# A change to a kernel

A Trainium2 kernel in raw Bass. Each change is traced through the code before it is run; then its result is given, and at the end why.

## The inputs

From the reference program:

~~~python
D_MODEL = 1024
BATCH = 1
SEQ = 1024
DEPTH = 2
ML_HEADS = 4
ML_DK = 64
ML_DV = 128
ML_CHUNK = 64
CONV_K = 4
GLA_HEADS = 4
GLA_DK = 64
GLA_DV = 128
GLA_CHUNK = 64
GLA_LOWRANK = 16
GLA_TAU = 16.0
ML_QK_W = ML_HEADS * ML_DK
ML_V_W = ML_HEADS * ML_DV
GLA_QK_W = GLA_HEADS * GLA_DK
GLA_V_W = GLA_HEADS * GLA_DV
AB_SPLITS = (2 * ML_QK_W, ML_V_W, ML_V_W, ML_HEADS, ML_HEADS, GLA_QK_W, GLA_QK_W, GLA_V_W, GLA_V_W, GLA_LOWRANK)
AB_IN = sum(AB_SPLITS)
AB_OUT = ML_V_W + GLA_V_W
SWA_Q_HEADS = 16
SWA_KV_HEADS = 2
SWA_HEAD_DIM = 64
SWA_GROUP = SWA_Q_HEADS // SWA_KV_HEADS
WINDOW = 128
ROT_DIM = SWA_HEAD_DIM // 4
ROPE_THETA = 500000.0
QKV_W = (SWA_Q_HEADS + 2 * SWA_KV_HEADS) * SWA_HEAD_DIM
N_GROUPS = 4
EXPERTS_PER_GROUP = 8
N_EXPERTS = N_GROUPS * EXPERTS_PER_GROUP
TOP_K = 2
D_FF_EXPERT = 512
MOE_BLOCK = 128
EPS = 1e-6
kernel_name = "hybrid_mlstm_gla_swa_hmoe"
F32 = jnp.float32
~~~

The reference program's inputs, by name, type and shape:

~~~text
x: float32 [1, 1024, 1024]
positions: int32 [1, 1024]
mix_norm: float32 [2, 1024]
ffn_norm: float32 [2, 1024]
final_norm: float32 [1024]
ab_w_in: float32 [1, 1024, 3096]
ab_conv_w: float32 [1, 4, 512]
ab_conv_b: float32 [1, 512]
ml_igate_b: float32 [1, 4]
ml_fgate_b: float32 [1, 4]
ml_head_norm: float32 [1, 512]
gla_w_lr_up: float32 [1, 16, 256]
gla_gate_b: float32 [1, 256]
gla_head_norm: float32 [1, 512]
ab_w_out: float32 [1, 1024, 1024]
swa_w_qkv: float32 [1, 1024, 1280]
swa_b_qkv: float32 [1, 1280]
swa_sinks: float32 [1, 16]
swa_w_o: float32 [1, 1024, 1024]
swa_b_o: float32 [1, 1024]
router_group_w: float32 [2, 1024, 4]
router_group_b: float32 [2, 4]
router_expert_w: float32 [2, 1024, 32]
router_expert_b: float32 [2, 32]
expert_w_gate: float32 [2, 32, 1024, 512]
expert_w_up: float32 [2, 32, 1024, 512]
expert_w_down: float32 [2, 32, 512, 1024]
~~~

## The kernel

This version passes the check below. Parts that the changes do not touch are left out, as marked.

~~~python
from contextlib import ExitStack
import concourse.bass as bass
from concourse import mybir
F32 = mybir.dt.float32
F32R = mybir.dt.float32r
I32 = mybir.dt.int32
U32 = mybir.dt.uint32
ALU = mybir.AluOpType
ACT = mybir.ActivationFunctionType
AX = mybir.AxisListType
ds = bass.ds
P = 128
BANK = 512
EPS = 1e-6
NEG = -1e30
ML_HEADS, GLA_HEADS, DK, DV = 4, 4, 64, 128
CONV_K = 4
LOWRANK = 16
# ... lines 19 to 23 left out
N_GROUPS, PER_GROUP, TOP_K = 4, 8, 2
N_EXPERTS = N_GROUPS * PER_GROUP
def bc(ap, axis, n):
    a = ap.unsqueeze(axis)
    shape = list(a.shape)
    shape[axis] = n
    return a.broadcast_to(shape)
class Memory:
# ... lines 32 to 41 left out
    def sb(self, name, shape, dtype=F32):
        return self.ctx.enter_context(self.nc.sbuf_tensor(f"{self.prefix}_{name}", shape, dtype))
    def ps(self, name, shape, dtype=F32):
        return self.ctx.enter_context(self.nc.psum_tensor(f"{self.prefix}_{name}", shape, dtype))
    def sem(self, name):
        self.sems.append(self.nc.alloc_semaphore(f"{self.prefix}_{name}"))
# ... lines 48 to 50 left out
def broadcast_row(dram_row, n):
    return dram_row.rearrange("(a n) -> a n", a=1).broadcast_to([n, dram_row.shape[0]])
# ... lines 53 to 103 stand in the diff
    else:
        last = v.tensor_tensor(R.before[:, t % 4], R.before[:, (t - 1) % 4].bitcast(F32), R.both[:, (t - 1) % 4].bitcast(F32), ALU.add)
    return last
def rank_tokens(mm, c, R, logits, t, ranks):
    mm(ranks, c["tri_strict"][:], R.both[:, t % 4], start=True, stop=False)
    return mm(ranks, c["ones_exact"][:], R.before[:, t % 4], start=False, stop=True)
def take_ranks(v, R, t, ranks):
    return v.tensor_tensor(R.work, R.hot[:, t % 2], bc(ranks, 1, 2), ALU.mult)
def mark_slots(v, dve, c, R, t):
# ... lines 113 to 159 stand in the diff
class FirstExpert:
    def __init__(self, mem, layer):
        self.hi_ready = mem.sem(f"first{layer}_hi_ready")
        self.gathered = [mem.sem(f"first{layer}_gathered{j}") for j in range(2)]
    def place(self, nc, layer, keeper):
# ... lines 165 to 174 left out
def experts(nc, keeper, c, A, layer, R, logits, weight, u_rows, y_rows, raw, raw_ready, over, after, ahead):
    E, UNITS, RAW, SPLIT = N_EXPERTS, 12, len(raw), 4
# ... lines 177 to 180 left out
    with ExitStack() as ctx:
        mem = Memory(nc, ctx, f"exp{layer}", keeper)
# ... lines 183 to 192 left out
        (last_hi, last_lo), hot = split_tensor(mem, "last", [P, 1024]), mem.sb("hot", [P, 8, P], F32R)
        hid_hi, hid_lo = split_tensor(mem, "hid", [P, 4, P])
        silu, hid = mem.sb("silu", [P, BANK]), mem.sb("hid", [P, BANK])
        rows_u, rows_y = R.rows_u, R.rows_y
        g_top, g_sum, g_shift, top = mem.sb("g_top", [P, 8]), mem.sb("g_sum", [P, 8]), mem.sb("g_shift", [P, 8, 4]), mem.sb("top", [P, 2, 8])
        late, w_last, token, tokens, w_slot = mem.sb("late", [P, 2, 8]), mem.sb("w_last", [P, 8]), mem.sb("token", [P, 1]), mem.sb("tokens", [P, 8]), mem.sb("w_slot", [P, 1])
# ... lines 199 to 217 left out
        def sync(sp):
            def load(unit, src):
                s = raw_slot(unit)
                sp.wait_ge(lo_ready[split_slot((0, unit[1] - RAW))], lo_count((unit[0], unit[1] - RAW)))
                dst = raw[s][:].rearrange("p (k n) -> p k n", k=src.shape[1])
                sp.dma_start(dst, src).then_inc(raw_ready[s], 16)
# ... lines 224 to 281 left out
                    last = nc.tensor.transpose(x_turned[:, k], x_rows[j][:, k * P:(k + 1) * P], c["ident"][:])
# ... lines 283 to 311 left out
                    last = nc.tensor.transpose(hid_turned[:, k], hid[:, k * P:(k + 1) * P], c["ident"][:])
# ... lines 313 to 322 left out
                nc.tensor.transpose(x_turned[:, k % 4], c["ident"][:], c["ident"][:])
# ... lines 324 to 326 left out
                    last = nc.tensor.transpose(x_turned[:, k], x_rows[0][:, k * P:(k + 1) * P], c["ident"][:])
# ... lines 328 to 350 left out
                nc.tensor.transpose(x_turned[:, k % 4], c["ident"][:], c["ident"][:])
            down_of(E - 1, (last_pair, 6))
        def scalar(act):
# ... lines 354 to 374 left out
            nc.scalar.activation(top[:, 1], top[:, 1], ACT.Exp).then_inc(powered, 1)
            for half, (turned, done) in enumerate(((first_turned, first_hi), (x_turned_s, x_hi_s))):
                act.wait_ge(turned, 1)
# ... lines 378 to 413 left out
        def vector(dve):
# ... lines 415 to 417 left out
            def make_lo(unit):
                dve.wait_ge(hi_ready, number(unit) + 1)
                hi, lo = split[split_slot(unit)]
                nc.vector.tensor_tensor(lo[:], raw[raw_slot(unit)][:], hi[:].bitcast(F32), ALU.subtract).then_inc(lo_ready[split_slot(unit)], 1)
            def x_low(e):
                dve.wait_ge(x_hi_s, e + 1)
                nc.vector.tensor_tensor(x_lo[:], x_turned[:], x_hi[:].bitcast(F32), ALU.subtract).then_inc(x_cols_s, 1)
# ... lines 425 to 429 left out
            def hid_low(e):
                dve.wait_ge(hid_hi_s, e + 1)
                nc.vector.tensor_tensor(hid_lo[:], hid_turned[:], hid_hi[:].bitcast(F32), ALU.subtract).then_inc(hid_cols_s, 1)
# ... lines 433 to 439 stand in the diff
            make_lo((-1, 9))
            for half, (made, done) in enumerate(((first_hi, first_lo), (x_hi_s, x_cols_s))):
                part = slice(4 * half, 4 * half + 4)
                dve.wait_ge(made, 1)
                v.tensor_tensor(x_lo[:, part], x_turned[:, part], x_hi[:, part].bitcast(F32), ALU.subtract).then_inc(done, 1)
# ... lines 445 to 457 left out
            v.tensor_scalar(tokens[:], c["limits"][:, 0:8], -1.0, token[:], ALU.mult, ALU.add)
# ... lines 459 to 464 left out
                v.tensor_tensor(last_parts[:].rearrange("p (t n) -> p t n", t=8), bc(c["ident"][:], 1, 8), bc(w_last[:], 2, P), ALU.mult)\
# ... lines 466 to 476 left out
                v.tensor_scalar(hot[:, t], c["iota"][:], tokens[:, t:t + 1], None, ALU.is_equal)
            if weighted:
                dve.wait_ge(spread, 1)
                dve.drain()
                v.tensor_tensor(last_parts[:], hot[:].bitcast(F32).rearrange("p t n -> p (t n)"), y_out[:], ALU.mult).then_inc(y_copied, 1)
# ... lines 482 to 525 left out
    X = Stage()
    X.sync, X.gpsimd, X.tensor, X.scalar, X.vector = sync, gpsimd, tensor, scalar, vector
    X.w_last, X.multiply_last, X.until_last_rows, X.until_rows_stored, X.until_all_stored, X.until_last_unit, X.until_slot_read = (
        w_last, multiply_last, until_last_rows, until_rows_stored, until_all_stored, until_last_unit, until_slot_read)
    return X
def experts_over(nc, keeper, c, A, layer, R, u_rows, y_rows):
# ... lines 532 to 536 left out
        mem = Memory(nc, ctx, f"over{layer}", keeper)
# ... lines 538 to 591 left out
                    last = nc.tensor.transpose(x_turned[:, k], x_rows[:, k * P:(k + 1) * P], c["ident"][:])
# ... lines 593 to 601 left out
                    last = nc.tensor.transpose(hid_turned[:, k], hid[:, k * P:(k + 1) * P], c["ident"][:])
# ... lines 603 to 629 left out
    X = Stage()
    X.sync, X.gpsimd, X.tensor, X.scalar, X.vector = sync, gpsimd, tensor, scalar, vector
    return X
def load_first_units(sp, A, layer, raw, raw_ready, slots=range(6)):
    for m, (name, e) in enumerate((("expert_w_gate", 0), ("expert_w_up", 0), ("expert_w_gate", 1))):
        src = A[name][layer, e].rearrange("(p a k) n -> a p k n", p=P, a=2)
        for half in range(2):
# ... lines 637 to 639 left out
            sp.dma_start(raw[s][:].rearrange("p (k n) -> p k n", k=4), src[half]).then_inc(raw_ready[s], 16)
# ... lines 641 to 667 left out
def make_constants(nc, mem, A):
    c = {}
    for name, shape, dt in (
        ("ident", [P, P], F32), ("tri", [P, P], F32), ("tri_strict", [P, P], F32R), ("ones_exact", [P, P], F32R),
# ... lines 672 to 681 stand in the diff
    params = [("mix_gain0", A["mix_norm"][0], 8), ("mix_gain1", A["mix_norm"][1], 8), ("ml_gain", A["ml_head_norm"][0], 4), ("gla_gain", A["gla_head_norm"][0], 4),
              ("conv_b", A["ab_conv_b"][0], 4)] + [(f"conv_w{j}", A["ab_conv_w"][0, j], 4) for j in range(CONV_K)]
# ... lines 684 to 690 stand in the diff
        at += n
    loads = [
        (c["gate_bias"][:, 0:4], broadcast_row(A["ml_igate_b"][0], P)),
        (c["gate_bias"][:, 4:8], broadcast_row(A["ml_fgate_b"][0], P)),
        (c["sinks"][:], broadcast_row(A["swa_sinks"][0], P)),
        (c["lr_up"][0:LOWRANK, :], A["gla_w_lr_up"][0]),
        (c["lr_up"][LR_LOW:LR_LOW + LOWRANK, :], A["gla_w_lr_up"][0]),
        (c["lr_up"][LR_LOW + LOWRANK:LR_LOW + LOWRANK + 1, :], A["gla_gate_b"]),
# ... lines 699 to 710 stand in the diff
    down, up = ([[-1, P]], 1), ([[1, P]], -1)
    for name, (pattern, step), op, fill in (
        ("ident", down, ALU.not_equal, 1.0), ("tri", up, ALU.is_ge, 0.0),
        ("tri_gla", up, ALU.is_ge, 0.0), ("causal_add", down, ALU.is_ge, NEG),
    ):
        nc.gpsimd.affine_select(out=c[name][:], in_=c[name][:], pattern=pattern, compare_op=op, fill=fill,
                                base=0, channel_multiplier=step)
    nc.gpsimd.affine_select(out=c["last_row"][:], in_=c["last_row"][:], pattern=[[0, P]], compare_op=ALU.is_gt,
                            fill=1.0, base=P - 1, channel_multiplier=-1)
    for slot, (pattern, step), op in ((0, up, ALU.is_gt), (1, down, ALU.is_ge)):
        part = c["swa_add"][:, slot]
        nc.gpsimd.affine_select(out=part, in_=part, pattern=pattern, compare_op=op, fill=NEG,
                                base=0, channel_multiplier=step)
    pool.drain()
# ... lines 725 to 735 stand in the diff
    with ExitStack() as ctx:
        ahead.place(nc, 0, None)
        mem = Memory(nc, ctx, "l0")
# ... lines 739 to 759 left out
        with ExitStack() as under:
            exact = Memory(nc, under, "l0e").sb("exact", [P, 1024], F32R)
# ... lines 762 to 778 left out
        heads = lambda x: x.rearrange("p (h t) -> p h t", h=4)
# ... lines 780 to 785 stand in the diff
        neg_m, floor, s_inter, k_weight, decay = (small(x) for x in ("neg_m", "floor", "s_inter", "k_weight", "decay"))
        mean, shift, den, den_intra, inv = (small(x) for x in ("mean", "shift", "den", "den_intra", "inv"))
        spread, rstd = small("spread", 8), small("rstd", 8)
# ... lines 789 to 792 left out
        bank = lambda n: pairs[n // 2][:, (n % 2) * BANK:(n % 2 + 1) * BANK]
# ... lines 794 to 798 left out
        P_, Q_ = bank(2), bank(3)
# ... lines 800 to 806 stand in the diff
        sum_bank = lambda u, b: P_ if u < MIXED or (u, b) == (MIXED, 1) else ODD if (u, b) == (T - 1, 0) else EVEN
        row_bank = lambda u, half: Q_ if (u, half) < (MIXED - 1, 1) else bank(1 - half)
# ... lines 809 to 830 left out
        value = lambda t, mixer, a, b: h[:, t, mixer * BANK + a:mixer * BANK + b]
        span = lambda t: slice(P * t, P * (t + 1))
        place = lambda i: (i + 5) % UNITS
        taken_after = lambda n: n if n <= GATES else n - (VALUES - GATES)
# ... lines 835 to 842 stand in the diff
                    for i in range(first, end):
# ... lines 844 to 853 left out
                sp.wait_ge(s["filled"], 1)
                for dst, src in const_loads:
                    sp.dma_start(dst, src).then_inc(s["consts_ready"], 16)
# ... lines 857 to 860 left out
                load_units(35, 43)
# ... lines 862 to 868 stand in the diff
                def load_gates(t):
# ... lines 870 to 884 left out
                sp.dma_start(gain_row[:], broadcast_row(A["ffn_norm"][0], P)).then_inc(s["gain_ready"], 16)
# ... lines 886 to 903 left out
                sp.wait_ge(s["consts_ready"], 16 * len(const_loads))
# ... lines 905 to 911 stand in the diff
                pool.drain()
                pool.sem_inc(s["filled"], 1)
# ... lines 914 to 922 left out
                g.tensor_tensor(small_lo, by_kind, small_hi.bitcast(F32), ALU.subtract).then_inc(s["small_split"], 1)
                pool.drain()
                pool.wait_ge(s["rows_made"], 1)
                g.memset(small_cols[LR_LOW:IF_HIGH], 1.0).then_inc(s["cleared"], 1)
                pool.wait_ge(s["z_logged"], 1)
                pool.wait_ge(s["z_min"], 4)
                g.tensor_tensor(alpha_flat, alpha_flat, z_log, ALU.subtract).then_inc(s["la_made"], 1)
# ... lines 930 to 933 left out
                def end_keys(t):
# ... lines 935 to 937 left out
                    if t == 1:
                        pool.wait_ge(s["made"], 40)
# ... lines 940 to 943 left out
                    for a in range(2):
                        last = g.tensor_tensor(by_chunk(k_end[t % 2][:])[:, a], by_chunk(gqk[:, 2:4, span(t)])[:, a], bc(g_exp[:, a, 2 * t:2 * t + 2], 2, GLA_CHUNK), ALU.mult)
                    last.then_inc(s["k_end_made"], 1)
                end_keys(0)
# ... lines 948 to 954 stand in the diff
# ... lines 955 to 959 left out
            def _(pe):
                mm = nc.tensor.matmul
                pe.wait_ge(s["filled"], 1)
                def early_turns(n):
                    for k in range(n):
                        nc.tensor.transpose(bank(3)[:, (k % 4) * P:(k % 4 + 1) * P], c["ident"][:], c["ident"][:])
# ... lines 966 to 971 left out
                        last = nc.tensor.transpose(x_turned[t % 2][:, k], rows[t % 2][:, k * P:(k + 1) * P], c["ident"][:])
# ... lines 973 to 983 left out
                def group_part(g, k):
# ... lines 985 to 1001 left out
                    at = place(8 * slab + k)
                    for j in range(2):
# ... lines 1004 to 1010 left out
                        if k == 7:
                            last.then_inc(s["made"], 1)
                    if quarter == 3 and k < 7:
                        last.then_inc(s["unit_done"], 1)
                def turn_if():
                    pe.wait_ge(s["small_copied"], 4)
                    rows_ = slice(IF_HIGH, IF_LOW + 8)
                    for t in range(T):
                        last = nc.tensor.transpose(if_turned[:, t], small_cols[rows_, span(t)], c["ident"][rows_, rows_])
# ... lines 1020 to 1036 left out
                        last = nc.tensor.transpose(bank(6 + t % 2)[:, span(head)], bc(r[:, t, head], 1, P), c["ident"][:])
# ... lines 1038 to 1077 left out
                        nc.tensor.transpose(C_[:, a * P:(a + 1) * P], qk[:, 2 + a, span(t)], c["ident"][:])
                    for a in range(2):
                        last = nc.tensor.transpose(C_[:, 256 + a * P:256 + (a + 1) * P], k_end[t % 2][:, a], c["ident"][:])
# ... lines 1081 to 1085 left out
                        last = nc.tensor.transpose(C_[:, j * P:(j + 1) * P], prob[:, j * P:(j + 1) * P], c["ident"][:])
# ... lines 1087 to 1117 left out
                def ml_intra(t):
# ... lines 1119 to 1121 left out
                    for head in range(4):
                        at = 2 * (head % 2) + head // 2
                        last = mm(AB[:, head * DV:(head + 1) * DV], prob_t[:, at * P:(at + 1) * P], value(t, 0, head * DV, (head + 1) * DV), start=True, stop=True)
                    last.then_inc(s["ml_made"], 1)
                def gla_intra(t):
                    pe.wait_ge(s["s_even_made"], t + 1)
                    for head in range(4):
                        a, half = head // 2, head % 2
                        at = 2 * half + a
# ... lines 1131 to 1159 left out
                        last = nc.tensor.transpose(out_bank(u, half)[:, (k % 4) * P:(k % 4 + 1) * P], h[:, u, k * P:(k + 1) * P], c["ident"][:])
# ... lines 1161 to 1193 left out
                        last = nc.tensor.transpose(row_bank(u, half)[:, (k % 4) * P:(k % 4 + 1) * P], h[:, u, k * P:(k + 1) * P], c["ident"][:])
# ... lines 1195 to 1271 left out
                        nc.tensor.transpose(ODD[:, (k % 4) * P:(k % 4 + 1) * P], c["ident"][:], c["ident"][:])
                def after_mixing():
# ... lines 1274 to 1307 left out
                    enter(b)
# ... lines 1309 to 1315 stand in the diff
                pe.wait_ge(s["by_channel_made"], 1)
# ... lines 1317 to 1352 left out
            def _(act):
# ... lines 1354 to 1356 left out
                act.wait_ge(s["filled"], 1)
# ... lines 1358 to 1365 left out
                def unit_high(i):
# ... lines 1367 to 1370 left out
                    if before >= 0 and before % 8 == 7:
                        act.wait_ge(s["made"], before + 1)
                    elif before >= 0:
                        act.wait_ge(s["unit_done"], 7 * (before // 8) + before % 8 + 1)
                    a.activation(unit_hi[:, place(i)], raw[i % RAW][:], ACT.Copy, scale=c["mix_gain0"][:, i % 8:i % 8 + 1]).then_inc(s["unit_hi_made"], 1)
                def copy_small(half):
# ... lines 1377 to 1380 left out
                    for rows_ in (slice(0, LR_LOW + LOWRANK), slice(IF_HIGH, IF_LOW + 8)):
                        a.activation(small_cols[rows_, half * BANK:(half + 1) * BANK], x[rows_], ACT.Copy).then_inc(s["small_copied"], 1)
# ... lines 1383 to 1584 left out
            def _(dve):
# ... lines 1586 to 1601 left out
                def take(n):
                    slab, j = n // 8, n % 8
                    dve.wait_ge(s["made"], n + 1)
                    if slab < 2:
                        half, m = j // 4, j % 4
                        dst = qk[:, m, 3 + half * BANK:3 + (half + 1) * BANK] if slab == 0 else gqk[:, m, half * BANK:(half + 1) * BANK]
                    else:
                        dst = value(j, slab - 4, 0, BANK)
# ... lines 1610 to 1625 left out
                    v.tensor_tensor(shifted[:, t], heads(bank(6 + t % 2)), bc(c["causal_add"][:], 1, 4), ALU.add).then_inc(s["spread_taken"], 1)
# ... lines 1627 to 1647 left out
                v.tensor_copy(c["by_channel"][:], bank(0)[:, 0:60])
# ... lines 1649 to 1814 left out
                def w_low(k):
                    dve.wait_ge(s["w_hi_made"], k + 1)
                    v.scalar_tensor_tensor(w_lo[:, k], w_raw[:, k], c["y_gain"][:, k:k + 1], w_hi[:, k].bitcast(F32), ALU.mult, ALU.subtract).then_inc(s["w_lo_made"], 1)
                def out_low(u, half):
                    part = slice(4 * half, 4 * half + 4)
                    dve.wait_ge(s["o_hi_made"], 2 * u + half + 1)
                    v.tensor_tensor(o_lo[:, part], chunks(out_bank(u, half)), o_hi[:, part].bitcast(F32), ALU.subtract).then_inc(s["o_lo_made"], 1)
# ... lines 1822 to 1851 left out
                def take_logits(u, t_ranked, t_entered, summed=None):
# ... lines 1853 to 1855 left out
                    if t_entered >= 0:
                        dve.wait_ge(s["entered"], t_entered + 1)
                    last = v.scalar_tensor_tensor(logits[:, u], logits_at(u), scale[:, u:u + 1], c["router_b"][:, 0], ALU.mult, ALU.add)
# ... lines 1859 to 1861 left out
                        last = take_entries(v, R, t_entered, entered_at(t_entered))
# ... lines 1863 to 1874 stand in the diff
                def ranks_of(t):
# ... lines 1876 to 1956 left out
                dve.wait_ge(s["counted"], 1)
# ... lines 1958 to 1964 stand in the diff
    GROUPS, PER, T = 4, 4, 8
# ... lines 1966 to 1969 left out
    with ExitStack() as ctx:
# ... lines 1971 to 1973 left out
            first.sb("before", [P, 5 * 2048])
            o_hi, o_lo = split_tensor(first, "o", [P, 8, P])
        mem = Memory(nc, ctx, "l1", keeper)
# ... lines 1977 to 1988 left out
        with ExitStack() as under:
            late = Memory(nc, under, "l1k", keeper).sb("late", [P, 3, 1024])
# ... lines 1991 to 1996 left out
        work = [mem.sb(f"work{j}", [P, 1024]) for j in range(7)]
        work, split_work = [[x[n] for n in (3, 4, 0, 5, 6, 1, 2)] for x in (work, split_work)]
# ... lines 1999 to 2004 left out
        top, neg_top, total, sink_part = ([mem.sb(f"{x}{j}", [P, PER]) for j in range(3)] for x in ("top", "neg_top", "total", "sink_part"))
# ... lines 2006 to 2013 left out
        masked = [work[n][:] for n in (3, 4, 5)]
        r_rows = [q[:, t + 2, 0:1024] for t in range(5)] + [raw_ring[4][:, 0:1024], late[:, 1], late[:, 2]]
        r_cols = chunks(bias_o)
        turned = mem.ps("turned", [P, 8, P])
# ... lines 2018 to 2020 left out
# ... lines 2021 to 2027 stand in the diff
        names = ("pos_ready", "bias_ready", "bias_o_ready", "kv_ready", "router_ready", "gain_ready", "reduced", "sines", "tables",
# ... lines 2029 to 2091 left out
        def sync(sp):
# ... lines 2093 to 2112 left out
            sp.dma_start(row_a[:], broadcast_row(A["swa_b_qkv"][0], P)).then_inc(s["bias_ready"], 16)
            for t in range(1, T):
                load_y(t)
                if t == 2:
# ... lines 2117 to 2123 stand in the diff
            sp.wait_ge(s["taken"], 2 * T)
            sp.dma_start(row_a[:, 0:1024], broadcast_row(A["ffn_norm"][1], P)).then_inc(s["gain_ready"], 16)
# ... lines 2126 to 2145 left out
        def gpsimd(pool):
# ... lines 2147 to 2165 left out
            for t in range(T):
# ... lines 2167 to 2171 left out
                pool.wait_ge(s["rooted"], t + 1)
# ... lines 2173 to 2179 stand in the diff
                g.tensor_scalar(x, c["sums"][:, u:u + 1], 1.0 / 1024, EPS, ALU.mult, ALU.add)
                pool.drain()
                g.tensor_scalar(y.bitcast(I32), x.bitcast(I32), -0.5, float(0x5f3759df), ALU.mult, ALU.add)
# ... lines 2183 to 2199 left out
        def tensor(pe):
# ... lines 2201 to 2204 left out
                        last = nc.tensor.transpose(turned[:, k], h[:, 0, k * P:(k + 1) * P], c["ident"][:])
# ... lines 2206 to 2210 left out
                    last = nc.tensor.transpose(turned[:, k], h[:, t, k * P:(k + 1) * P], c["ident"][:])
# ... lines 2212 to 2262 left out
                    last = nc.tensor.transpose(turned[:, k], q[:, 0, k * P:(k + 1) * P], c["ident"][:])
# ... lines 2264 to 2268 left out
                nc.tensor.transpose(dst, q[:, t, n_q:n_qk], c["ident"][:]).then_inc(s["k_turned"], 1)
            def score(G):
# ... lines 2271 to 2281 left out
                for i in range(2):
                    for odd in range(2):
                        part = slice(HEAD_DIM * odd, HEAD_DIM * (odd + 1))
                        at = (2 * odd + i) * 2 * P
# ... lines 2286 to 2301 left out
                        last = nc.tensor.transpose(turned[:, PER * b + i], p_of[:, i, b], c["ident"][:])
# ... lines 2303 to 2341 left out
            def turn_rows(u, half):
# ... lines 2343 to 2354 left out
                dst = row_bank(u, half)
                for k in range(4 * half, 4 * half + 4):
                    last = nc.tensor.transpose(dst[:, (k % 4) * P:(k % 4 + 1) * P], h[:, u, k * P:(k + 1) * P], c["ident"][:])
# ... lines 2358 to 2377 left out
                enter_tokens(nc.tensor.matmul, R, entered_at(t)).then_inc(s["entered"], 1)
# ... lines 2379 to 2383 left out
                    nc.tensor.transpose(product[:, BANK + (k % 4) * P:BANK + (k % 4 + 1) * P], c["ident"][:], c["ident"][:])
# ... lines 2385 to 2434 left out
                    nc.tensor.transpose(spare[:, (k % 4) * P:(k % 4 + 1) * P], c["ident"][:], c["ident"][:])
# ... lines 2436 to 2590 left out
        def vector(dve):
# ... lines 2592 to 2646 left out
                v.scalar_tensor_tensor(by_head(masked[j]), by_head(scores), HEAD_DIM ** -0.5, bc(c["swa_add"][:, first:].rearrange("p b k -> p (b k)"), 1, PER), ALU.mult, ALU.add)\
# ... lines 2648 to 2667 left out
            def out_low(G):
# ... lines 2669 to 2674 left out
                v.tensor_tensor(lo[:, 2 * g:2 * g + 2], out[:, 0:2 * P].rearrange("p (k q) -> p k q", k=2), hi[:, 2 * g:2 * g + 2].bitcast(F32), ALU.subtract).then_inc(s["o_lo_made"], 1)
# ... lines 2676 to 2698 left out
            def take_logits(u, t_ranked, t_entered):
# ... lines 2700 to 2703 left out
                if t_entered >= 0:
                    dve.wait_ge(s["entered"], t_entered + 1)
                last = v.scalar_tensor_tensor(logits[:, u], logits_at(u), scale[:, u:u + 1], c["router_b"][:, 1], ALU.mult, ALU.add)
# ... lines 2707 to 2711 left out
                dve.drain()
# ... lines 2713 to 2721 stand in the diff
            def ranks_of(t):
# ... lines 2723 to 2749 left out
            for G in range(LAST):
# ... lines 2751 to 2773 left out
                if g == 2 and u >= 0:
# ... lines 2775 to 2777 left out
                    if 1 <= w < T - 3:
# ... lines 2779 to 2786 stand in the diff
            a, b = T - 2, T - 1
# ... lines 2788 to 2793 left out
            dve.wait_ge(s["entered"], a - 1)
# ... lines 2795 to 2815 left out
            dve.wait_ge(s["counted"], 1)
# ... lines 2817 to 2823 stand in the diff
    T, ACC, both = 8, 4, (2, 4, 6)
    with ExitStack() as ctx:
        mem = Memory(nc, ctx, "finish", keeper)
# ... lines 2827 to 2833 left out
        diag_made, summed, combined, rooted, gain_ready, made, stored = (
            mem.sem(x) for x in ("diag_made", "summed", "combined", "rooted", "gain_ready", "made", "stored"))
        def sync_early(sp):
            pass
        def sync(sp):
            before.until_last_unit(sp, 4)
            sp.dma_start(gain[:], broadcast_row(A["final_norm"], P)).then_inc(gain_ready, 16)
# ... lines 2841 to 2845 left out
            for t in range(T):
                sp.wait_ge(made, t + 1)
# ... lines 2848 to 2851 left out
        def tensor(pe):
            mm = nc.tensor.matmul
            def rows(t):
                if t == 0:
                    for k in range(14):
                        at = BANK + (k % 4) * P
                        nc.tensor.transpose(acc[3][:, at:at + P], c["ident"][:], c["ident"][:])
# ... lines 2859 to 2889 left out
        def vector(dve):
# ... lines 2891 to 2898 left out
            def normed(t):
# ... lines 2900 to 2904 left out
                nc.vector.scalar_tensor_tensor(h[:, t], h[:, t], scale[:, t:t + 1], gain[:], ALU.mult, ALU.mult).then_inc(made, 1)
# ... lines 2906 to 2915 left out
def program(nc, A, out):
    u_rows = nc.dram_tensor("u_rows", (1024, 1024), F32, kind="Internal").ap()
    gate_rows = nc.dram_tensor("gate_rows", (1024, 1024), F32, kind="Internal").ap()
    y_rows = nc.dram_tensor("y_rows", (2048, 1024), F32, kind="Internal").ap()
# ... lines 2920 to 2926 stand in the diff
        ring_ready = [[mem.sem(f"ring{layer}_ready{j}") for j in range(6)] for layer in range(2)]
# ... lines 2928 to 2959 left out
~~~

## The check

Each version is built for the chip and then run in the instruction-level simulator with its race detector on. The run must end, and the outputs must be finite and agree with the reference within bounds. A version can fail by a data race, a semaphore race, a deadlock, NaN or inf, wrong values, a read of memory that it has not written, or a refusal by the build. The simulator fills memory that was never written with NaN and refuses most reads of bytes that still belong to an earlier tile.

## Change 1, to the kernel above

~~~diff
--- before.py
+++ after.py
@@ -53,51 +53,40 @@
 LR_LOW, IF_HIGH, IF_LOW = 32, 64, 96
 LEVELS = 1024 // P
 TABLE = LEVELS * N_EXPERTS
-UNUSED = 4096
-FAR = 99.0
+UNUSED = 2048
+GROUP_COLS, ROUTED = 8, 8 + N_EXPERTS
 class Routing:
     def __init__(self, mem):
-        self.hot, self.top = mem.sb("hot", [P, 2, 2, N_EXPERTS]), mem.sb("top", [P, 2, 8])
+        self.hot, self.top = mem.sb("hot", [P, 2, 2, N_EXPERTS]), mem.sb("top", [P, 8, 8])
         self.rows_u, self.rows_y = mem.sb("rows_u", [P, TABLE], I32), mem.sb("rows_y", [P, TABLE], I32)
         self.late, self.levels = mem.sb("late", [P, 2, 8]), mem.sb("levels", [1, 1], I32)
         small = mem.sb("choice", [P, 8])
-        self.g_top, self.g_idx, self.idx, self.g_flags = small[:, 0:1], small[:, 1:2], small[:, 2:3], small[:, 4:8]
+        self.most, self.filled = small[:, 0:1], small[:, 1:2]
     def scratch(self, x, exact, y):
         self.slot_hot, self.valued = exact[:, 0:256].rearrange("p (k n) -> p k n", k=2), x[:, 0:64].rearrange("p (k n) -> p k n", k=2)
         self.block_hot, self.work = exact[:, 256:768].rearrange("p (k l n) -> p k l n", k=2, l=LEVELS), x[:, 256:320].rearrange("p (k n) -> p k n", k=2)
-        self.none, self.table = x[:, 0:256], x[:, 256:512]
         self.both, self.before = (exact[:, at:at + 128].rearrange("p (t e) -> p t e", t=4) for at in (768, 896))
-        self.made, self.masked, self.flags = y[:, 0:256], y[:, 256:288], y[:, 288:320]
-        self.reached, self.level = y[:, 320:338].rearrange("p (k l) -> p k l", k=2), y[:, 338:354].rearrange("p (k l) -> p k l", k=2)
-        self.below, self.slot, self.place = y[:, 354:356], y[:, 356:358], y[:, 358:360]
-def take_top(v, dve, c, R, t, k):
-    far = c["far"][:, 0:N_EXPERTS]
-    v.tensor_reduce(R.top[:, k, t:t + 1], R.masked, AX.X, ALU.max)
+        self.made, self.masked = y[:, 0:256], y[:, 256:288]
+        self.group_top, self.full = y[:, 288:296], y[:, 296:304]
+        self.group_at, self.chosen_at = y[:, 304:312].bitcast(U32), y[:, 312:320].bitcast(U32)
+        self.place, self.slot, self.level = (y[:, at:at + 2].bitcast(I32) for at in (320, 322, 324))
+def choose_first(v, dve, c, R, logits, t):
+    groups = logits[:, t, 0:GROUP_COLS]
+    v.max(R.group_top, groups)
     dve.drain()
-    v.scalar_tensor_tensor(R.flags, R.masked, R.top[:, k, t:t + 1], far, ALU.is_ge, ALU.mult)
+    v.max_index(R.group_at, R.group_top, groups)
     dve.drain()
-    v.tensor_reduce(R.idx, R.flags, AX.X, ALU.min)
+    v.tensor_scalar(R.masked, c["group"][:], R.group_at[:, 0:1], NEG, ALU.not_equal, ALU.mult)
     dve.drain()
-    v.tensor_scalar(R.hot[:, t % 2, k], far, R.idx, None, ALU.is_equal)
+    v.tensor_tensor(R.masked, R.masked, logits[:, t, GROUP_COLS:ROUTED], ALU.add)
     dve.drain()
-def choose_first(v, dve, c, R, logits, t):
-    v.tensor_reduce(R.g_top, logits[:, t, 0:4], AX.X, ALU.max)
+def choose_last(v, dve, c, R, t):
+    v.max(R.top[:, t], R.masked)
     dve.drain()
-    v.scalar_tensor_tensor(R.g_flags, logits[:, t, 0:4], R.g_top, c["far"][:, 0:4], ALU.is_ge, ALU.mult)
+    v.max_index(R.chosen_at, R.top[:, t], R.masked)
     dve.drain()
-    v.tensor_reduce(R.g_idx, R.g_flags, AX.X, ALU.min)
+    v.tensor_tensor(R.hot[:, t % 2], bc(c["iota"][:, 0:N_EXPERTS], 1, 2), bc(R.chosen_at[:, 0:2], 2, N_EXPERTS), ALU.is_equal)
     dve.drain()
-    v.tensor_scalar(R.masked, c["group_far"][:], R.g_idx, NEG, ALU.not_equal, ALU.mult)
-    dve.drain()
-    v.tensor_tensor(R.masked, R.masked, logits[:, t, 4:36], ALU.add)
-    dve.drain()
-def choose_second(v, dve, c, R, t):
-    take_top(v, dve, c, R, t, 0)
-    return choose_last(v, dve, c, R, t)
-def choose_last(v, dve, c, R, t):
-    v.scalar_tensor_tensor(R.masked, R.hot[:, t % 2, 0], NEG, R.masked, ALU.mult, ALU.add)
-    dve.drain()
-    take_top(v, dve, c, R, t, 1)
     v.tensor_tensor(R.both[:, t % 4], R.hot[:, t % 2, 0], R.hot[:, t % 2, 1], ALU.add)
     if t == 0:
         last = v.tensor_scalar(R.before[:, 0], R.hot[:, 0, 0], 0.0, None, ALU.mult)
@@ -113,47 +102,37 @@
     v.tensor_reduce(R.place, R.work, AX.X, ALU.add)
     v.tensor_tensor(R.valued, R.hot[:, t % 2], bc(c["value"][:, :, t], 2, N_EXPERTS), ALU.mult)
     dve.drain()
-    v.tensor_tensor(R.reached, bc(R.place, 2, LEVELS + 1), bc(c["limits"][:], 1, 2), ALU.is_ge)
+    v.tensor_scalar(R.slot, R.place, P - 1, None, ALU.bitwise_and)
+    v.tensor_scalar(R.level, R.place, 7, None, ALU.logical_shift_right)
     dve.drain()
-    v.tensor_tensor(R.level, R.reached[:, :, 0:LEVELS], R.reached[:, :, 1:], ALU.subtract)
-    v.tensor_reduce(R.below, R.reached[:, :, 1:], AX.X, ALU.add)
+def mark_hot(v, dve, c, R, t, marked):
+    for k in range(2):
+        v.tensor_scalar(R.slot_hot[:, k], c["iota"][:], R.slot[:, k:k + 1], None, ALU.is_equal)
+    for k in range(2):
+        last = v.scalar_tensor_tensor(R.block_hot[:, k], bc(c["iota"][:, 0:LEVELS], 2, N_EXPERTS), R.level[:, k:k + 1], bc(R.valued[:, k], 1, LEVELS), ALU.is_equal, ALU.mult)
+    last.then_inc(marked, 1)
     dve.drain()
-    v.scalar_tensor_tensor(R.slot, R.below, -float(P), R.place, ALU.mult, ALU.add)
-def mark_hot(v, dve, c, R, t):
-    for k in range(2):
-        v.tensor_tensor(R.block_hot[:, k], bc(R.level[:, k], 2, N_EXPERTS), bc(R.valued[:, k], 1, LEVELS), ALU.mult)
-    dve.drain()
-    v.tensor_scalar(R.late[:, :, t], R.block_hot[:, :, 0, N_EXPERTS - 1].bitcast(F32), 0.0, None, ALU.is_gt)
-    for k in range(2):
-        last = v.tensor_scalar(R.slot_hot[:, k], c["iota"][:], R.slot[:, k:k + 1], None, ALU.is_equal)
-    return last
-def mark_places(v, dve, c, R, t):
+    v.tensor_scalar(R.late[:, :, t], R.block_hot[:, :, 0, N_EXPERTS - 1].bitcast(F32), 0.0, None, ALU.not_equal)
+def mark_places(v, dve, c, R, t, marked):
     mark_slots(v, dve, c, R, t)
-    return mark_hot(v, dve, c, R, t)
+    mark_hot(v, dve, c, R, t, marked)
 def enter_tokens(mm, R, entered):
     for k in range(2):
         last = mm(entered, R.slot_hot[:, k], R.block_hot[:, k].rearrange("p l n -> p (l n)"), start=(k == 0), stop=(k == 1))
     return last
 def take_entries(v, R, t, entered):
     if t == 0:
-        return v.tensor_copy(R.made, entered)
-    return v.tensor_tensor(R.made, R.made, entered, ALU.add)
+        return v.tensor_scalar(R.made, entered, float(UNUSED), None, ALU.add)
+    return v.tensor_tensor(R.rows_y[:] if t + 1 == LEVELS else R.made, R.made, entered, ALU.add)
 def take_levels(v, dve, c, R, counted):
-    full = R.flags[:, 0:LEVELS]
-    v.tensor_reduce(R.g_top, counted, AX.X, ALU.max)
+    v.tensor_reduce(R.most, counted, AX.X, ALU.max)
     dve.drain()
-    v.tensor_scalar(full, c["limits"][:, 1:], R.g_top, None, ALU.is_lt)
+    v.tensor_scalar(R.full, c["limits"][:, 1:], R.most, None, ALU.is_lt)
     dve.drain()
-    v.tensor_reduce(R.g_idx, full, AX.X, ALU.add)
+    v.tensor_reduce(R.filled, R.full, AX.X, ALU.add)
     dve.drain()
-    v.tensor_copy(R.levels[:], R.g_idx[0:1, :])
-def make_tables(v, dve, R):
-    v.tensor_scalar(R.none, R.made, 0.0, float(UNUSED + 1), ALU.is_equal, ALU.mult)
-    dve.drain()
-    v.scalar_tensor_tensor(R.table, R.made, -1.0, R.none, ALU.add, ALU.add)
-    dve.drain()
-    v.tensor_copy(R.rows_y[:], R.table)
-    dve.drain()
+    v.tensor_copy(R.levels[:], R.filled[0:1, :])
+def make_tables(v, R):
     return v.tensor_scalar(R.rows_u[:], R.rows_y[:], 1, None, ALU.logical_shift_right)
 def split_tensor(mem, name, shape):
     return mem.sb(f"{name}_hi", shape, F32R), mem.sb(f"{name}_lo", shape, F32R)
@@ -433,7 +412,7 @@
             v = nc.vector
             over.vector(dve)
             v.tensor_reduce(g_top[:], logits[:, :, 0:4], AX.X, ALU.max)
-            v.tensor_tensor(top[:, 1], R.top[:, 1], R.top[:, 0], ALU.subtract)
+            v.tensor_tensor(top[:, 1], R.top[:, :, 1], R.top[:, :, 0], ALU.subtract)
             dve.drain()
             v.tensor_tensor(g_shift[:], logits[:, :, 0:4], bc(g_top[:], 2, 4), ALU.subtract).then_inc(shifted, 1)
             make_lo((-1, 8))
@@ -672,10 +651,10 @@
         ("tri_gla", [P, P], F32), ("causal_add", [P, P], F32), ("last_row", [P, P], F32),
         ("swa_add", [P, 2, P], F32),
         ("iota", [P, P], F32), ("token2", [P, 8], F32), ("eps", [P, 1], F32), ("sums", [P, 8], F32),
-        ("far", [P, N_EXPERTS], F32), ("group_far", [P, N_EXPERTS], F32), ("value", [P, 2, 8], F32), ("limits", [P, LEVELS + 1], F32),
-        ("by_channel", [P, 60], F32), ("channel_rows", [60, P], F32),
+        ("group", [P, N_EXPERTS], F32), ("value", [P, 2, 8], F32), ("limits", [P, LEVELS + 1], F32),
+        ("by_channel", [P, 60], F32),
         ("gate_bias", [P, 8], F32), ("sinks", [P, Q_HEADS], F32),
-        ("lr_up", [LR_LOW + LOWRANK + 1, GLA_HEADS * DK], F32), ("router_b", [P, 2, 36], F32),
+        ("lr_up", [LR_LOW + LOWRANK + 1, GLA_HEADS * DK], F32), ("router_b", [P, 2, ROUTED], F32),
     ):
         c[name] = mem.sb(name, shape, dt)
     c["ones"] = c["ones_exact"][:].bitcast(F32)
@@ -684,7 +663,7 @@
     params += [(f"ffn_gain{layer}", A["ffn_norm"][layer], 8) for layer in range(2)]
     at, row_loads = 0, []
     for name, src, n in params:
-        row_loads.append((c["channel_rows"][at:at + n, :], src.rearrange("(k p) -> k p", p=P)))
+        row_loads.append((slice(at, at + n), src.rearrange("(k p) -> k p", p=P)))
         c[name] = c["by_channel"][:, at:at + n]
         if name == "ml_gain":
             c["y_gain"] = c["by_channel"][:, at:at + 8]
@@ -699,12 +678,13 @@
     ]
     for layer in range(2):
         loads.append((c["router_b"][:, layer, 0:4], broadcast_row(A["router_group_b"][layer], P)))
-        loads.append((c["router_b"][:, layer, 4:36], broadcast_row(A["router_expert_b"][layer], P)))
+        loads.append((c["router_b"][:, layer, GROUP_COLS:ROUTED], broadcast_row(A["router_expert_b"][layer], P)))
     return c, row_loads, loads
-def fill_patterns(nc, c, pool):
+def fill_patterns(nc, c, pool, router):
     for name, value in (("ident", 0.0), ("eps", EPS), ("ones_exact", 1.0), ("tri", 1.0), ("tri_gla", 1.0 / GLA_TAU),
-                        ("causal_add", 0.0), ("last_row", 0.0), ("swa_add", 0.0), ("lr_up", 0.0)):
+                        ("causal_add", 0.0), ("last_row", 0.0), ("swa_add", 0.0), ("lr_up", 0.0), ("router_b", NEG)):
         nc.gpsimd.memset(c[name][:].bitcast(F32), value)
+    nc.gpsimd.memset(router[:, :, 4:GROUP_COLS], 0.0)
     nc.gpsimd.iota(c["iota"][:], pattern=[[1, P]], base=0, channel_multiplier=0, allow_small_or_imprecise_dtypes=True)
     nc.gpsimd.iota(c["token2"][:], pattern=[[2 * P, 8]], base=0, channel_multiplier=2, allow_small_or_imprecise_dtypes=True)
     pool.drain()
@@ -725,11 +705,10 @@
     nc.gpsimd.tensor_tensor(c["tri_strict"][:], c["tri"][:], c["ident"][:], ALU.subtract)
     nc.gpsimd.memset(c["tri_gla"][0:GLA_CHUNK, GLA_CHUNK:P], 0.0)
     for group in range(N_GROUPS):
-        nc.gpsimd.memset(c["group_far"][:, PER_GROUP * group:PER_GROUP * (group + 1)], group - FAR)
+        nc.gpsimd.memset(c["group"][:, PER_GROUP * group:PER_GROUP * (group + 1)], float(group))
     nc.gpsimd.tensor_scalar(c["limits"][:], c["iota"][:, 0:LEVELS + 1], float(P), None, ALU.mult)
-    nc.gpsimd.tensor_scalar(c["far"][:], c["iota"][:, 0:N_EXPERTS], -FAR, None, ALU.add)
     for k in range(2):
-        nc.gpsimd.tensor_scalar(c["value"][:, k], c["token2"][:], float(1 + k), None, ALU.add)
+        nc.gpsimd.tensor_scalar(c["value"][:, k], c["token2"][:], float(k - UNUSED), None, ALU.add)
     pool.drain()
 def layer0(nc, c, A, h, row_loads, const_loads, logits, router, gate_rows, u_rows, R, raw_ring, ring_ready, ahead):
     T, SLOTS, RAW, UNITS = 8, 3, 3, 9
@@ -780,6 +759,7 @@
         small = lambda name, n=4: mem.sb(name, [P, T, n])
         prep = mem.sb("prep", [P, 384])
         R.scratch(scratch[:], exact[:], prep[:])
+        channel_rows = prep[0:60, 0:P]
         part_of = lambda at, n: prep[:, at:at + T * n].rearrange("p (t n) -> p t n", t=T)
         if_rows = part_of(0, 8)
         fabs, lexp, logf, bcum, r, top, m_prev, big_m, carried, m_last = (part_of(64 + 32 * j, 4) for j in range(10))
@@ -800,7 +780,7 @@
         if_turned = bank(5)[:, 0:T * (IF_LOW + 8 - IF_HIGH)].rearrange("p (t n) -> p t n", t=T)
         ranks_at = lambda t: (Q_ if t + 1 < T else bank(0))[:, 64:64 + N_EXPERTS]
         entered_at = lambda t: (Q_ if t + 1 < T else C_)[:, 128:128 + TABLE]
-        logits_at = lambda u: (Q_ if u < T - 2 else P_)[:, 0:36]
+        logits_at = lambda u: (Q_ if u < T - 2 else P_)[:, 0:ROUTED]
         counted = bank(1)[:, 0:N_EXPERTS]
         MIXED = T - 2
         out_bank = lambda u, half: Q_ if u < MIXED else (C_, AB)[half]
@@ -835,8 +815,8 @@
         with nc.Block() as block:
             @block.sync
             def _(sp):
-                for dst, src in row_loads:
-                    sp.dma_start(dst, src).then_inc(s["rows_ready"], 16)
+                for rows_, src in row_loads:
+                    sp.dma_start(channel_rows[rows_], src).then_inc(s["rows_ready"], 16)
                 sp.dma_start(small_raw[:, :, 0, 0:LOWRANK], w_in_small[:, :, LR0:LR0 + LOWRANK]).then_inc(s["small_ready"], 16)
                 sp.dma_start(small_raw[:, :, 1, 0:8], w_in_small[:, :, IF0:IF0 + 8]).then_inc(s["small_ready"], 16)
                 def load_units(first, end):
@@ -862,7 +842,7 @@
                 keep_gates(30, 32)
                 load_units(43, 48)
                 sp.dma_start(router[:, :, 0:4], A["router_group_w"][0].rearrange("(k p) n -> p k n", p=P)).then_inc(s["router_ready"], 16)
-                sp.dma_start(router[:, :, 4:36], A["router_expert_w"][0].rearrange("(k p) n -> p k n", p=P)).then_inc(s["router_ready"], 16)
+                sp.dma_start(router[:, :, GROUP_COLS:ROUTED], A["router_expert_w"][0].rearrange("(k p) n -> p k n", p=P)).then_inc(s["router_ready"], 16)
                 def load_w(k):
                     sp.wait_ge(s["made"], 40 + 2 * (k // 2) + 2)
                     sp.dma_start(w_raw[:, k], w_out[k]).then_inc(w_ready[k], 16)
@@ -905,7 +885,7 @@
             @block.gpsimd
             def _(pool):
                 g = nc.gpsimd
-                fill_patterns(nc, c, pool)
+                fill_patterns(nc, c, pool, router)
                 g.memset(small_raw[:, :, 0, LOWRANK:32], 0.0)
                 g.memset(small_raw[:, :, 1, 8:32], 0.0)
                 g.memset(qk[:, :, 0:CONV_K - 1], 0.0)
@@ -948,7 +928,7 @@
                 end_keys(1)
                 end_keys(2)
                 pool.wait_ge(s["router_ready"], 32)
-                g.tensor_tensor(router[:], router[:], bc(c["ffn_gain0"], 2, 36), ALU.mult).then_inc(s["router_scaled"], 1)
+                g.tensor_tensor(router[:], router[:], bc(c["ffn_gain0"], 2, ROUTED), ALU.mult).then_inc(s["router_scaled"], 1)
                 for t in range(3, T):
                     end_keys(t)
                 pool.wait_ge(s["o_made"], 2 * T)
@@ -1309,7 +1289,7 @@
                     idle_turns(18)
                 turn_x(0)
                 pe.wait_ge(s["rows_ready"], 16 * len(row_loads))
-                nc.tensor.transpose(bank(0)[:, 0:60], c["channel_rows"][:], c["ident"][0:60, 0:60]).then_inc(s["by_channel_turned"], 1)
+                nc.tensor.transpose(bank(0)[:, 0:60], channel_rows, c["ident"][0:60, 0:60]).then_inc(s["by_channel_turned"], 1)
                 for t in range(1, 4):
                     turn_x(t)
                 small_product(0)
@@ -1863,12 +1843,11 @@
                     last.then_inc(s["logits_made"], 1)
                     dve.drain()
                     choose_first(v, dve, c, R, logits, u)
-                    take_top(v, dve, c, R, u, 0)
                     if summed is not None:
                         residual(summed, 0)
                     choose_last(v, dve, c, R, u).then_inc(s["chosen"], 1)
                 def mark(t):
-                    mark_places(v, dve, c, R, t).then_inc(s["marked"], 1)
+                    mark_places(v, dve, c, R, t, s["marked"])
                 def entries_of(t):
                     dve.wait_ge(s["entered"], t + 1)
                     take_entries(v, R, t, entered_at(t))
@@ -1958,7 +1937,7 @@
                 take_levels(v, dve, c, R, counted)
                 entries_of(b)
                 dve.drain()
-                make_tables(v, dve, R)
+                make_tables(v, R)
 def layer1(nc, keeper, before, c, A, h, weight, y_rows, logits, router, u_rows, R, raw_ring, ring_ready, S, ahead):
     n_q, n_kv, half = Q_HEADS * HEAD_DIM, KV_HEADS * HEAD_DIM, ROT // 2
     n_qk, n_heads = n_q + n_kv, Q_HEADS + KV_HEADS
@@ -2021,7 +2000,7 @@
         scores, out, product, Q_ = wide[0][:, 0:2 * BANK], wide[0][:, 2 * BANK:], wide[1][:, 0:2 * BANK], wide[1][:, 2 * BANK:]
         four = lambda x: x.rearrange("p (k n) -> p k n", k=4)
         row_bank = lambda u, half: Q_ if u < T - 2 else scores[:, half * BANK:(half + 1) * BANK]
-        logits_at = lambda u: Q_[:, 0:36] if u < T - 2 else turned[:, 4 * (u - T + 2), 0:36]
+        logits_at = lambda u: Q_[:, 0:ROUTED] if u < T - 2 else turned[:, 4 * (u - T + 2), 0:ROUTED]
         ranks_at = lambda t: Q_[:, 64:64 + N_EXPERTS] if t < T - 2 else out[:, 64:64 + N_EXPERTS] if t < T - 1 else turned[:, 0, 64:64 + N_EXPERTS]
         entered_at = lambda t: (out if t in (T - 3, T - 1) else Q_)[:, 128:128 + TABLE]
         counted = product[:, 0:N_EXPERTS]
@@ -2117,7 +2096,7 @@
                     sp.wait_ge(s["rows_in"], 1)
                     sp.dma_start(bias_o, broadcast_row(A["swa_b_o"][0], P)).then_inc(s["bias_o_ready"], 16)
                     sp.dma_start(router[:, :, 0:4], A["router_group_w"][1].rearrange("(k p) n -> p k n", p=P)).then_inc(s["router_ready"], 16)
-                    sp.dma_start(router[:, :, 4:36], A["router_expert_w"][1].rearrange("(k p) n -> p k n", p=P)).then_inc(s["router_ready"], 16)
+                    sp.dma_start(router[:, :, GROUP_COLS:ROUTED], A["router_expert_w"][1].rearrange("(k p) n -> p k n", p=P)).then_inc(s["router_ready"], 16)
             sp.wait_ge(s["qkv_made"], T)
             for u in range(4):
                 sp.dma_start(w_raw[:, 2 * u:2 * u + 2], w_o[:, 2 * u:2 * u + 2]).then_inc(w_ready[u], 16)
@@ -2173,7 +2152,7 @@
                 g.tensor_tensor(h[:, t], h[:, t], bias_o, ALU.add).then_inc(s["h_biased"], 1)
             rotate(T - 1)
             pool.wait_ge(s["router_ready"], 32)
-            g.tensor_tensor(router[:], router[:], bc(c["ffn_gain1"], 2, 36), ALU.mult).then_inc(s["router_scaled"], 1)
+            g.tensor_tensor(router[:], router[:], bc(c["ffn_gain1"], 2, ROUTED), ALU.mult).then_inc(s["router_scaled"], 1)
             def inverse_root(u):
                 x, y, near = root[:, u:u + 1], scale[:, u:u + 1], newton[:, 0:1]
                 pool.wait_ge(s["h_squared"], u + 1)
@@ -2713,9 +2692,9 @@
             def choose_one(t):
                 choose_first(v, dve, c, R, logits, t)
             def choose_two(t):
-                choose_second(v, dve, c, R, t).then_inc(s["chosen"], 1)
+                choose_last(v, dve, c, R, t).then_inc(s["chosen"], 1)
             def mark(t):
-                mark_places(v, dve, c, R, t).then_inc(s["marked"], 1)
+                mark_places(v, dve, c, R, t, s["marked"])
             def entries_of(t):
                 dve.wait_ge(s["entered"], t + 1)
                 take_entries(v, R, t, entered_at(t))
@@ -2779,8 +2758,7 @@
                         mark_slots(v, dve, c, R, w - 1)
                 if g == 3 and w >= 0:
                     if 1 <= w < T - 3:
-                        dve.drain()
-                        mark_hot(v, dve, c, R, w - 1).then_inc(s["marked"], 1)
+                        mark_hot(v, dve, c, R, w - 1, s["marked"])
                     choose_one(w)
                 for k in W_O_LOW_AT.get(G, ()):
                     w_o_low(k)
@@ -2817,7 +2795,7 @@
             take_levels(v, dve, c, R, counted)
             entries_of(b)
             dve.drain()
-            make_tables(v, dve, R)
+            make_tables(v, R)
     S.sync, S.gpsimd, S.tensor, S.scalar, S.vector, S.sync_early, S.scalar_early, S.vector_early = sync, gpsimd, tensor, scalar, vector, sync_early, scalar_early, vector_early
     S.until_first_tile = until_first_tile
 def finish(nc, keeper, before, c, A, h, weight, y_rows, out, S):
@@ -2920,7 +2898,7 @@
     with ExitStack() as ctx:
         mem = Memory(nc, ctx, "base")
         h = mem.sb("h", [P, 8, 1024])
-        logits, router, weight = mem.sb("logits", [P, 8, 36]), mem.sb("router", [P, 8, 36]), mem.sb("weight", [P, 2, 8])
+        logits, router, weight = mem.sb("logits", [P, 8, ROUTED]), mem.sb("router", [P, 8, ROUTED]), mem.sb("weight", [P, 2, 8])
         R = Routing(mem)
         c, row_loads, const_loads = make_constants(nc, mem, A)
         ahead = [FirstExpert(mem, layer) for layer in range(2)]
~~~

### Trace

1. The diff in order.
- `Routing`: `UNUSED` 4096 to 2048, `GROUP_COLS` 8, `ROUTED` 40. `R.top` becomes [P,8,8]; `most` and `filled` replace the `choice` views; scratch views of `y` run to column 326, some as U32 or I32.
- Choice: reduce and flag chains become `v.max` and `v.max_index`.
- `mark_slots`/`mark_hot`: bit operations on I32; the `marked` increment moves inside.
- `take_entries`, `take_levels`, `make_tables`: offset 2048, last sum straight into `rows_y`.
- Experts: `R.top[:, :, 1]` and `R.top[:, :, 0]`.
- Constants: `far`, `group_far` and `channel_rows` go; `group` comes; `router_b` is 40 wide and filled with NEG; `value` is shifted; router columns 4:8 are zeroed.
- Layer 0: `channel_rows = prep[0:60, 0:P]`; router DMAs, scale and `logits_at` become 40 wide. Layer 1 gets the same widths and the new `mark_hot` call.
- `program`: `logits` and `router` become 40 wide.

2. Space. Per partition in fp32 words: `top` +48, `logits` +32, `router` +32, `router_b` +8, `far` -32, `channel_rows` -128, `group` 0. The net is -40 words, so no new pressure from this sum.

3. `channel_rows` in `prep`. Does anything write those bytes before the transpose reads them? The row loads write 8+8+4+4+4+16+8+8 = 60 rows of 128 columns, so all of `prep[0:60, 0:128]` is written. PE waits `rows_ready` at 16 times the load count before the transpose. `if_rows` uses columns 0:64 and `fabs`, `lexp` columns 64:128. Their data come from `if_turned`, which PE produces in `turn_if`, after the small products and so after this transpose. Matmuls complete in program order, per the Trainium skill's TensorE page, so a DVE wait on the later transposes covers the read. The exact DVE lines are left out. Nothing printed writes `prep` earlier.

4. Router columns 4:8. The DMAs write 0:4 and 8:40, so who writes 4:8? `nc.gpsimd.memset(router[:, :, 4:GROUP_COLS], 0.0)` runs in `fill_patterns`, before `pool.sem_inc(s["filled"], 1)`, with a drain between. Layer 0 scales with `ffn_gain0`: 0 stays 0. Layer 1 reloads 0:4 and 8:40 in the same tensor and 4:8 is still 0. The product there is 0 and the bias NEG, so the logit is -1e30, finite. The DMAs touch other columns and come after the wait on `filled`.

5. `router_b`. The memset to NEG covers 40 columns and the bias loads overwrite 0:4 and 8:40. Could the memset land after a load? Sync waits `s["filled"]` before `const_loads`, so the order holds. Columns 4:8 keep NEG.

6. `choose_first`, t = 0. `v.max` reads eight logits: four real, four -1e30. Output is eight sorted values. Drain. `max_index` writes U32 indices; slot 0 holds the group, 0 to 3. Drain. `tensor_scalar(R.masked, c["group"][:], R.group_at[:, 0:1], NEG, not_equal, mult)`: is a U32 pointer scalar beside an fp32 immediate legal? The Trainium skill's page on scalar operands says a [P,1] scalar is read at its own dtype and converted; the immediate is fp32 whatever that dtype. The result is 0 in the chosen group and -1e30 elsewhere. Adding logits 8:40 gives shape [P,32], with a drain on both sides. `group` is built as 0.0, 1.0, 2.0, 3.0 over blocks of 8.

7. `choose_last`. `v.max(R.top[:, t], R.masked)`: the chosen group has exactly eight experts, so the eight values are its logits. Indices 0 and 1 are distinct even on a tie. `hot` compares iota 0:32 with the index broadcast to [P,2,32]. U32 beside F32 inputs is converted per stream; values stay below 32. Drains stand between max, max_index, hot and both. In layer 0 `residual(summed, 0)` falls between the halves; `masked` was drained at the end of `choose_first`.

8. Expert weights. `R.top[:, :, 1]` is [P,8] over t with stride 8, matching `top[:, 1]`. At t = 7 it reads column 57, written by `R.top[:, 7]`. Same meaning: second minus first.

9. `mark_slots`. `v.tensor_reduce(R.place, R.work, AX.X, ALU.add)` now writes I32. The sum is one rank, 0 to 1023, exact in fp32. The suspicion is a builder check on a non-fp32 accumulation output. The Trainium skill does not say that such an output is refused; VectorE computes in fp32 and converts at write. This stays open as a residual risk. After the drain, slot = place AND 127 and level = place >> 7. For 0: 0, 0; for 300: 44, 2; for 1023: 127, 7. Both operations have integer input and output, raw bits. A drain follows.

10. `mark_hot`. `slot_hot` takes an I32 scalar compared with iota; `block_hot` is [P,8,32] = (iota 0:8 == level) * valued. All operands start at partition 0. The increment sits on the k = 1 `block_hot`, behind the other three writes. Is a write uncovered? VectorE's queue is strict FIFO and three earlier instructions precede the incrementing one; the old code likewise put it after its k = 0 write. What closes it is the DRAIN gap on the VectorE page: the next op does not start until the pipe empties. `late` then reads `block_hot` after an explicit drain, while PE also only reads.

11. The removed `dve.drain()` in layer 1 before `mark_hot`: the needed ordering of slot and level is closed by the drain that now ends `mark_slots`; `valued` was drained sooner still. `late` for t is now written after `marked`. Its consumer lines in `experts` are left out; the printed stage boundaries put much DVE work and several drains after the last one.

12. Values entered. `value` = 256t + 2p + k - 2048: t = 0, p = 0, k = 0 gives -2048; t = 3, p = 5, k = 1 gives -1269; t = 7, p = 127, k = 1 gives -1. None is 0, so `not_equal 0` for `late` is right. The magnitude is at most 2048, the same range as the old 1 to 2048. An empty cell sums to 0 and ends as 2048; an entered one as its token row 0 to 2047.

13. `take_entries`. t = 0 writes `made` = entered + 2048; t = 1 to 6 add; t = 7 writes `rows_y` I32, 256 columns. `entries_of(b)` with b = 7 comes last, then `dve.drain()`, then `rows_u = rows_y >> 1`. Empty cells give 2048 and 1024, one past the 2048-row and 1024-row tensors. The gathers' bounds lines are left out; 4096 and 2048 were also past the end, so a limit on the last valid row treats both alike.

14. `take_levels`. `most`, `full`, `filled` are chained with drains; `full` lies at 296:304, away from `made` at 0:256, which `entries_of(b)` reads later. `group_top` at 288:296 does not overlap either. The tail of `y` falls from 360 to 326.

15. PSUM widths. `Q_[:, 0:40]` stays clear of ranks at 64:96 and entries at 128:384, in one bank. `turned[:, 4*k, 0:40]` lies within 128 columns. Semaphore counts are unchanged: `rows_ready` is still one 16 per load, `marked` one per tile.

16. Weighing. No certain fault appears. The riskiest new access is `channel_rows` in `prep`, closed by the `rows_ready` wait and PE program order ahead of `turn_if`. The open risk is the I32 reduction output at build, then unseen bounds for index 2048. The forecast is that the version passes.

Verdict before the run: it passes the check (chance of passing: 70 in 100).

### Result

The version was refused by the build.

~~~text
ValueError: Not accumulating in float32! This might be a precision bug. Fix or silence `with nc.allow_low_precision(reason=...):`
  line 1901, in _: mark(w - 1)
  line 1850, in mark: mark_places(v, dve, c, R, t, s["marked"])
  line 117, in mark_places: mark_slots(v, dve, c, R, t)
  line 102, in mark_slots: v.tensor_reduce(R.place, R.work, AX.X, ALU.add)
~~~

## Trying a fix

Step 9 left this open: `R.place`, now an I32 view, is the output of `v.tensor_reduce` at line 102, reached through `mark`. The sum needs an fp32 output, followed by a drained conversion to I32 for the mask and shift.

~~~diff
--- before.py
+++ after.py
@@ -71,4 +71,5 @@
         self.group_at, self.chosen_at = y[:, 304:312].bitcast(U32), y[:, 312:320].bitcast(U32)
         self.place, self.slot, self.level = (y[:, at:at + 2].bitcast(I32) for at in (320, 322, 324))
+        self.place_sum = y[:, 326:328]
 def choose_first(v, dve, c, R, logits, t):
     groups = logits[:, t, 0:GROUP_COLS]
@@ -100,6 +101,8 @@
     return v.tensor_tensor(R.work, R.hot[:, t % 2], bc(ranks, 1, 2), ALU.mult)
 def mark_slots(v, dve, c, R, t):
-    v.tensor_reduce(R.place, R.work, AX.X, ALU.add)
+    v.tensor_reduce(R.place_sum, R.work, AX.X, ALU.add)
     v.tensor_tensor(R.valued, R.hot[:, t % 2], bc(c["value"][:, :, t], 2, N_EXPERTS), ALU.mult)
+    dve.drain()
+    v.tensor_copy(R.place, R.place_sum)
     dve.drain()
     v.tensor_scalar(R.slot, R.place, P - 1, None, ALU.bitwise_and)
~~~

The reduction now ends in fp32, and ranks up to 1023 convert exactly to I32. Drains stand on both sides of the copy. Columns 326:328 lie past every new view and inside the old tail of 360, so the space holds. The other printed reductions write fp32. What remains is a fault hidden by the refusal: an integer pointer scalar in `mark_hot`, the early `marked` increment, or the reuse of `prep`. These weigh moderately. Chance of passing: 77 in 100.

The patched version read memory that it had not written, or went out of bounds.

~~~text
RuntimeError: Attempt to read data for sbuf tensor l0_scratch (id: 74) accessed memory that's potentially conflicting with
  - l0e_exact (line 43, 
~~~

### A second try, on top of the first

The first cause held: the refusal is gone, and a fault it hid now shows. The run stops at a read of `l0_scratch` whose bytes conflict with `l0e_exact`; line 43 is the allocation in `sb`, and the rest is cut. `exact` comes from the `under` stack, so `scratch` likely lies on the same bytes. Then `R.valued`, words 0:64, shares words with `R.slot_hot`, words 0:256. The old `mark_hot` read `valued` for `block_hot`, words 256:768, drained, then wrote `slot_hot`. The change writes `slot_hot` first, so `block_hot` reads `valued` after it is overwritten. While the two share these words, the repair must finish every `valued` read before `slot_hot` is written. Restoring that order with its drain serves both layers without new space, and the increment moves to the last `slot_hot` write.

~~~diff
--- before.py
+++ after.py
@@ -111,7 +111,8 @@
 def mark_hot(v, dve, c, R, t, marked):
     for k in range(2):
-        v.tensor_scalar(R.slot_hot[:, k], c["iota"][:], R.slot[:, k:k + 1], None, ALU.is_equal)
+        v.scalar_tensor_tensor(R.block_hot[:, k], bc(c["iota"][:, 0:LEVELS], 2, N_EXPERTS), R.level[:, k:k + 1], bc(R.valued[:, k], 1, LEVELS), ALU.is_equal, ALU.mult)
+    dve.drain()
     for k in range(2):
-        last = v.scalar_tensor_tensor(R.block_hot[:, k], bc(c["iota"][:, 0:LEVELS], 2, N_EXPERTS), R.level[:, k:k + 1], bc(R.valued[:, k], 1, LEVELS), ALU.is_equal, ALU.mult)
+        last = v.tensor_scalar(R.slot_hot[:, k], c["iota"][:], R.slot[:, k:k + 1], None, ALU.is_equal)
     last.then_inc(marked, 1)
     dve.drain()
~~~

Both `block_hot` writes are now drained before `slot_hot` covers `valued`, as in the version that passed. `marked` still rises once per tile, with both operands of the entry matmul written, and `late` reads only `block_hot`, which `slot_hot` does not touch. `work` is reduced before `block_hot` covers its words. The message is cut, so the shared bytes are inferred; the reuse of `prep` and the later writing of `late` remain the main risks. Chance of passing: 77 in 100.

The patched version passed the check.

The run confirms the two patches together, though not on a chip. `R.place_sum` was run alone in the first try and ended the refusal; the restored order was not tested without it. The two patches cure both faults. The sharing of bytes was inferred past left-out lines, and the pass agrees with it. It gives up the new order in `mark_hot`, where `marked` rose on the last `block_hot` write, and adds a copy and two drains per tile. No other printed place needs mending.

## Why change 1 failed

The first rule comes from the build's message: an adding reduction must accumulate in float32 unless `nc.allow_low_precision` is given. Before the change `self.place` was `y[:, 358:360]` with no bitcast, which protected the line. A rank is at most 1023, so the check guarded against a loss that these values do not have.

The second rule comes from the check section: most reads of bytes that still belong to an earlier tile are refused. Here `exact` is the tile whose bytes the read of `scratch` met. Two names over one range are safe only while every read of a value written through the first comes before the write through the second. The old `mark_hot` kept to that with one drain between its two loops. The new order also gave `late` and `marked` new places, and neither matters to this rule.

If the two tensors start at the same byte, which the left-out lines do not show, then with the first patch alone `block_hot` would have been made from one-hot marks of `slot_hot` in place of token values, so the overlap is a fault of the program and not only of the check.

On a chip. The build refuses this version, so no program exists and nothing reaches a chip.

The trace in hindsight. Step 9 went wrong. It quoted the right line, noted that it "now writes I32" and named "a builder check on a non-fp32 accumulation output", then left this as a residual risk. The check section names "a refusal by the build" as a way to fail, and the exactness of 0 to 1023 does not matter to a check on dtype. Step 16 then put the open risk below a pass, and it called `channel_rows` in `prep` the riskiest new access, which neither message names.

Step 10 missed the second fault. It asked which writes the increment covers, but not whether `slot_hot` and `valued` may share bytes now that their order is swapped. Step 1 lists only the move of the increment.

Step 10 also rests on a false ground. It covers the earlier writes by the DRAIN gap, but the VectorE page calls that gap a start-to-start gap, "not a data-visibility fence". In the patched version the `block_hot` writes are drained before the increment; the first `slot_hot` write is not, as in the kernel before the change, and both passed.

The recounts in steps 2, 8, 12 and 14 hold: -40 words, column 57, -1269, and a tail of 326.

To carry over. When a change bitcasts or retypes a buffer from float32 to another dtype, list every unchanged instruction that writes it, and treat an adding `tensor_reduce` into it without `allow_low_precision` as refused by the build, however small the values are. When a change swaps two writes, first ask whether their buffers, or what they read, may share bytes.
